# Layer-1 SSD input projection (B1): wide two-stream matmuls, four rotating PSUM banks and folded evacuation

A Trainium2 kernel in raw Bass, reviewed for correctness before it was run.

## The reference

~~~python
import math
import jax, jax.numpy as jnp
from jax import lax
import numpy as np
D_MODEL = 2048
BATCH = 1
SEQ = 256
DEPTH = 2
N_MIXERS = 2
N_LAYERS_A = (DEPTH + 1) // 2
N_LAYERS_B = DEPTH // 2
NORM_EPS = 1e-6
PLE_DIM = 256
D_FF = -(-8 * D_MODEL // (3 * 256)) * 256
LRU_WIDTH = D_MODEL
LRU_HEADS = 8
LRU_BLOCK = LRU_WIDTH // LRU_HEADS
CONV_WIDTH = 4
LRU_C = 8.0
SSD_EXPAND = 2
SSD_INNER = SSD_EXPAND * D_MODEL
SSD_HEAD_DIM = 64
SSD_HEADS = SSD_INNER // SSD_HEAD_DIM
SSD_GROUPS = 8
SSD_HEADS_PER_GROUP = SSD_HEADS // SSD_GROUPS
SSD_STATE = 128
SSD_CHUNK = 128
SSD_CONV_DIM = SSD_INNER + 2 * SSD_GROUPS * SSD_STATE
SSD_IN_DIM = SSD_INNER + SSD_CONV_DIM + SSD_HEADS
SSD_NORM_GROUP = SSD_INNER // SSD_GROUPS
kernel_name = "hybrid_rglru_ssd_swiglu_ple"
def rmsnorm(x, g):
    xf = x.astype(jnp.float32)
    y = xf * lax.rsqrt(jnp.mean(xf * xf, axis=-1, keepdims=True) + NORM_EPS)
    return (y * g.astype(jnp.float32)).astype(x.dtype)
def causal_dwconv(x, w, b):
    W = w.shape[0]
    S = x.shape[1]
    xp = jnp.pad(x, ((0, 0), (W - 1, 0), (0, 0)))
    y = b + xp[:, 0:S] * w[0]
    for k in range(1, W):
        y = y + xp[:, k:k + S] * w[k]
    return y
def _lin_combine(c1, c2):
    a1, b1 = c1
    a2, b2 = c2
    return (a1 * a2, a2 * b1 + b2)
def rglru_mixer(u, w_in, conv_w, conv_b, w_gate_r, b_gate_r, w_gate_i, b_gate_i, lam, w_out):
    bsz, S, _ = u.shape
    xy = u @ w_in
    xr, yg = jnp.split(xy, 2, axis=-1)
    yg = jax.nn.gelu(yg, approximate=True)
    xr = causal_dwconv(xr, conv_w, conv_b)
    xb = xr.reshape(bsz, S, LRU_HEADS, LRU_BLOCK)
    r = jax.nn.sigmoid(jnp.einsum('bshi,hij->bshj', xb, w_gate_r) + b_gate_r).reshape(bsz, S, LRU_WIDTH)
    i = jax.nn.sigmoid(jnp.einsum('bshi,hij->bshj', xb, w_gate_i) + b_gate_i).reshape(bsz, S, LRU_WIDTH)
    log_a = -LRU_C * r.astype(jnp.float32) * jax.nn.softplus(-lam.astype(jnp.float32))
    a = jnp.exp(log_a)
    mult = jnp.sqrt(-jnp.expm1(2.0 * log_a))
    bterm = mult * (i * xr).astype(jnp.float32)
    _, hs = lax.associative_scan(_lin_combine, (a, bterm), axis=1)
    y = hs.astype(u.dtype) * yg
    return y @ w_out
def segsum(x):
    T = x.shape[-1]
    cs = jnp.cumsum(x, axis=-1)
    diff = cs[..., :, None] - cs[..., None, :]
    mask = jnp.tril(jnp.ones((T, T), dtype=bool))
    return jnp.where(mask, diff, -jnp.inf)
def ssd_scan(x, dt, A, Bm, Cm):
    b, S, H, P = x.shape
    L = SSD_CHUNK
    nc = S // L
    G, E, N = SSD_GROUPS, SSD_HEADS_PER_GROUP, SSD_STATE
    X = (x * dt[..., None]).reshape(b, nc, L, G, E, P)
    Adt = (A * dt).reshape(b, nc, L, G, E).transpose(0, 3, 4, 1, 2)
    Bc = Bm.reshape(b, nc, L, G, N)
    Cc = Cm.reshape(b, nc, L, G, N)
    A_cs = jnp.cumsum(Adt, axis=-1)
    Lmat = jnp.exp(segsum(Adt))
    CB = jnp.einsum('bclgn,bcsgn->bgcls', Cc, Bc)
    scores = CB[:, :, None] * Lmat
    y_diag = jnp.einsum('bgecls,bcsgep->bclgep', scores, X)
    decay_states = jnp.exp(A_cs[..., -1:] - A_cs)
    states = jnp.einsum('bclgn,bgecl,bclgep->bcgepn', Bc, decay_states, X)
    states = jnp.concatenate([jnp.zeros_like(states[:, :1]), states], axis=1)
    chunk_tot = jnp.pad(A_cs[..., -1], ((0, 0), (0, 0), (0, 0), (1, 0)))
    decay_chunk = jnp.exp(segsum(chunk_tot))
    states_in = jnp.einsum('bgezc,bcgepn->bzgepn', decay_chunk, states)[:, :-1]
    y_off = jnp.einsum('bclgn,bcgepn,bgecl->bclgep', Cc, states_in, jnp.exp(A_cs))
    return (y_diag + y_off).reshape(b, S, H, P)
def ssd_mixer(u, w_in, conv_w, conv_b, dt_bias, a_log, d_skip, norm_g, w_out):
    b, S, _ = u.shape
    G, N = SSD_GROUPS, SSD_STATE
    zxbcdt = u @ w_in
    z = zxbcdt[..., :SSD_INNER]
    xbc = zxbcdt[..., SSD_INNER:SSD_INNER + SSD_CONV_DIM]
    dt = zxbcdt[..., SSD_INNER + SSD_CONV_DIM:]
    xbc = jax.nn.silu(causal_dwconv(xbc, conv_w, conv_b))
    xs = xbc[..., :SSD_INNER].reshape(b, S, SSD_HEADS, SSD_HEAD_DIM).astype(jnp.float32)
    Bm = xbc[..., SSD_INNER:SSD_INNER + G * N].reshape(b, S, G, N).astype(jnp.float32)
    Cm = xbc[..., SSD_INNER + G * N:].reshape(b, S, G, N).astype(jnp.float32)
    dt = jax.nn.softplus(dt.astype(jnp.float32) + dt_bias.astype(jnp.float32))
    A = -jnp.exp(a_log.astype(jnp.float32))
    y = ssd_scan(xs, dt, A, Bm, Cm)
    y = y + d_skip.astype(jnp.float32)[:, None] * xs
    y = y.reshape(b, S, SSD_INNER) * jax.nn.silu(z.astype(jnp.float32))
    yg = y.reshape(b, S, SSD_GROUPS, SSD_NORM_GROUP)
    yg = yg * lax.rsqrt(jnp.mean(yg * yg, axis=-1, keepdims=True) + NORM_EPS)
    y = (yg.reshape(b, S, SSD_INNER) * norm_g.astype(jnp.float32)).astype(u.dtype)
    return y @ w_out
def swiglu(u, w_gate, w_up, w_down):
    return (jax.nn.silu(u @ w_gate) * (u @ w_up)) @ w_down
def setup_inputs(seed: int = 0) -> dict:
    key = jax.random.key(seed)
    ks = jax.random.split(key, 32)
    f32 = jnp.float32
    nrm = lambda k, shape, scale: jax.random.normal(k, shape, f32) * scale
    gain = lambda k, shape: 1.0 + 0.02 * jax.random.normal(k, shape, f32)
    x = jax.random.normal(ks[0], (BATCH, SEQ, D_MODEL), f32)
    p = jax.random.normal(ks[1], (DEPTH, BATCH, SEQ, PLE_DIM), f32)
    norm_mix_g = gain(ks[2], (DEPTH, D_MODEL))
    norm_ffn_g = gain(ks[3], (DEPTH, D_MODEL))
    norm_ple_g = gain(ks[4], (DEPTH, D_MODEL))
    final_norm_g = gain(ks[5], (D_MODEL,))
    a_w_in = nrm(ks[6], (N_LAYERS_A, D_MODEL, 2 * LRU_WIDTH), D_MODEL ** -0.5)
    a_conv_w = nrm(ks[7], (N_LAYERS_A, CONV_WIDTH, LRU_WIDTH), CONV_WIDTH ** -0.5)
    a_conv_b = nrm(ks[8], (N_LAYERS_A, LRU_WIDTH), 0.01)
    a_w_gate_r = nrm(ks[9], (N_LAYERS_A, LRU_HEADS, LRU_BLOCK, LRU_BLOCK), LRU_BLOCK ** -0.5)
    a_b_gate_r = nrm(ks[10], (N_LAYERS_A, LRU_HEADS, LRU_BLOCK), 0.01)
    a_w_gate_i = nrm(ks[11], (N_LAYERS_A, LRU_HEADS, LRU_BLOCK, LRU_BLOCK), LRU_BLOCK ** -0.5)
    a_b_gate_i = nrm(ks[12], (N_LAYERS_A, LRU_HEADS, LRU_BLOCK), 0.01)
    u_a = jax.random.uniform(ks[13], (N_LAYERS_A, LRU_WIDTH), f32, 0.9, 0.999)
    s_a = u_a ** (1.0 / LRU_C)
    a_lambda = jnp.log(s_a) - jnp.log1p(-s_a)
    a_w_out = nrm(ks[14], (N_LAYERS_A, LRU_WIDTH, D_MODEL), LRU_WIDTH ** -0.5)
    b_w_in = nrm(ks[15], (N_LAYERS_B, D_MODEL, SSD_IN_DIM), D_MODEL ** -0.5)
    b_conv_w = nrm(ks[16], (N_LAYERS_B, CONV_WIDTH, SSD_CONV_DIM), CONV_WIDTH ** -0.5)
    b_conv_b = nrm(ks[17], (N_LAYERS_B, SSD_CONV_DIM), 0.01)
    dt0 = jnp.exp(jax.random.uniform(ks[18], (N_LAYERS_B, SSD_HEADS), f32, math.log(1e-3), math.log(1e-1)))
    b_dt_bias = dt0 + jnp.log(-jnp.expm1(-dt0))
    b_a_log = jnp.log(jax.random.uniform(ks[19], (N_LAYERS_B, SSD_HEADS), f32, 1.0, 16.0))
    b_d_skip = 1.0 + 0.1 * jax.random.normal(ks[20], (N_LAYERS_B, SSD_HEADS), f32)
    b_norm_g = gain(ks[21], (N_LAYERS_B, SSD_INNER))
    b_w_out = nrm(ks[22], (N_LAYERS_B, SSD_INNER, D_MODEL), SSD_INNER ** -0.5)
    ffn_w_gate = nrm(ks[23], (DEPTH, D_MODEL, D_FF), D_MODEL ** -0.5)
    ffn_w_up = nrm(ks[24], (DEPTH, D_MODEL, D_FF), D_MODEL ** -0.5)
    ffn_w_down = nrm(ks[25], (DEPTH, D_FF, D_MODEL), D_FF ** -0.5)
    ple_w_proj = nrm(ks[26], (DEPTH, PLE_DIM, D_MODEL), PLE_DIM ** -0.5)
    ple_w_gate = nrm(ks[27], (DEPTH, D_MODEL, D_MODEL), D_MODEL ** -0.5)
    return {"x": x, "p": p, "norm_mix_g": norm_mix_g, "norm_ffn_g": norm_ffn_g,
            "norm_ple_g": norm_ple_g, "final_norm_g": final_norm_g,
            "a_w_in": a_w_in, "a_conv_w": a_conv_w, "a_conv_b": a_conv_b,
            "a_w_gate_r": a_w_gate_r, "a_b_gate_r": a_b_gate_r,
            "a_w_gate_i": a_w_gate_i, "a_b_gate_i": a_b_gate_i,
            "a_lambda": a_lambda, "a_w_out": a_w_out,
            "b_w_in": b_w_in, "b_conv_w": b_conv_w, "b_conv_b": b_conv_b,
            "b_dt_bias": b_dt_bias, "b_a_log": b_a_log, "b_d_skip": b_d_skip,
            "b_norm_g": b_norm_g, "b_w_out": b_w_out,
            "ffn_w_gate": ffn_w_gate, "ffn_w_up": ffn_w_up, "ffn_w_down": ffn_w_down,
            "ple_w_proj": ple_w_proj, "ple_w_gate": ple_w_gate}
def reference(x, p, norm_mix_g, norm_ffn_g, norm_ple_g, final_norm_g,
              a_w_in, a_conv_w, a_conv_b, a_w_gate_r, a_b_gate_r, a_w_gate_i, a_b_gate_i,
              a_lambda, a_w_out,
              b_w_in, b_conv_w, b_conv_b, b_dt_bias, b_a_log, b_d_skip, b_norm_g, b_w_out,
              ffn_w_gate, ffn_w_up, ffn_w_down, ple_w_proj, ple_w_gate):
    h = x
    for i in range(DEPTH):
        u = rmsnorm(h, norm_mix_g[i])
        j = i // N_MIXERS
        if i % N_MIXERS == 0:
            m = rglru_mixer(u, a_w_in[j], a_conv_w[j], a_conv_b[j], a_w_gate_r[j], a_b_gate_r[j],
                            a_w_gate_i[j], a_b_gate_i[j], a_lambda[j], a_w_out[j])
        else:
            m = ssd_mixer(u, b_w_in[j], b_conv_w[j], b_conv_b[j], b_dt_bias[j], b_a_log[j],
                          b_d_skip[j], b_norm_g[j], b_w_out[j])
        h = h + m
        h = h + swiglu(rmsnorm(h, norm_ffn_g[i]), ffn_w_gate[i], ffn_w_up[i], ffn_w_down[i])
        gate = jax.nn.sigmoid(rmsnorm(h, norm_ple_g[i]) @ ple_w_gate[i])
        h = h + gate * (p[i].astype(h.dtype) @ ple_w_proj[i])
    return rmsnorm(h, final_norm_g)
_drawn_inputs = setup_inputs
def setup_inputs(seed=0):
    import zlib
    import numpy as np
    out = dict(_drawn_inputs(seed))
    spreads = {}
    factors = {'norm_ffn_g': 3.036,
     'norm_ple_g': 64.0,
     'final_norm_g': 7.532,
     'a_b_gate_r': 40.772,
     'a_b_gate_i': 22.841,
     'b_conv_b': 6.804,
     'b_norm_g': 18.019}
    for name, (base, spread) in spreads.items():
        noise = np.random.default_rng([zlib.crc32(name.encode()), seed]).standard_normal(out[name].shape)
        drawn = base * np.exp(spread * noise) if base else spread * noise
        out[name] = __import__('jax').numpy.asarray(drawn.astype(out[name].dtype))
    for name, factor in factors.items():
        out[name] = (out[name] * factor).astype(out[name].dtype)
    return out
~~~

## The kernel before

This version passed the check below.

Parts that the change does not touch are left out, as marked.

~~~python
from contextlib import ExitStack
import concourse.bass as bass
from concourse import mybir
F32 = mybir.dt.float32
F32R = mybir.dt.float32r
ALU = mybir.AluOpType
ACT = mybir.ActivationFunctionType
P = 128
SEQ = 256
D = 2048
KT = D // P
EPS = 1e-6
ARENA = 11464
FF_TILES = 44
HALF = FF_TILES // 2
LRU_HEADS = 8
GROUPS = 8
HEADS = 64
GROUP_HEADS = HEADS // GROUPS
CHUNK = 128
RING = 4
LEAD = 3
BLOCK = P
PIECE = 8
LAST_HEAD = {0: (0, 1, 2), 1: (3, 4), 2: (5, 6), 3: (7,)}
WIDE = ("A2", "F1", "F2", "B2")
GELU_C = 0.7978845608028654
GELU_S = 0.044715 ** 0.5
BANKS4 = [2, 3, 0, 1]
BANKS2 = [0, 1]
GAINS = 7 * KT
A_PAR = 8
B_PAR = 38
def phase_table():
    t = [("A1", 0, 0, 4, [8] * 16, 8), ("A2", 0, 0, 4, [8] * 8, 4)]
    for layer in range(2):
        if layer == 1:
            for half in range(2):
                t.append(("B1", 1, half, 4, [8] * 20, 10))
                t.append(("B2", 1, half, 4, [8] * 8, 4))
        for half in range(2):
            t.append(("F1", layer, half, HALF // 2, [8] * 8, 4))
            t.append(("F2", layer, half, 4, [6, 5, 6, 5] * 4, 4))
        t.append(("PL", layer, 0, 8, [5, 5, 4, 4] * 2, 4))
    out, piece, group = [], 0, 0
    for name, layer, half, iters, widths, groups in t:
        out.append(dict(name=name, layer=layer, half=half, iters=iters, widths=widths, groups=groups,
                        piece0=piece, group0=group))
        piece += iters * len(widths)
        group += iters * groups
    return out
class Chain:
    def __init__(self, engine, semaphore):
        self.engine, self.semaphore, self.total = engine, semaphore, 0
        self.begin(0, 0)
    def begin(self, it, per_iteration):
        self.it, self.per, self.n = it, per_iteration, 0
    def mark(self, instruction):
        instruction.then_inc(self.semaphore, 1)
        self.n += 1
# ... lines 61 to 71 left out
def trunk(nc, t, out):
    with ExitStack() as ctx:
        def sb(name, shape, dt=F32):
            return ctx.enter_context(nc.sbuf_tensor(name, shape, dt))
        def sem(name):
            return ctx.enter_context(nc.semaphore(name))
        h = sb("h", [P, KT, SEQ])
        R = [sb(f"R{i}", [P, 2, HALF, SEQ], F32R) for i in range(2)]
        wraw = sb("wraw", [P, RING, PIECE * BLOCK])
        whi = sb("whi", [P, RING, PIECE * BLOCK], F32R)
        wlo = sb("wlo", [P, RING, PIECE * BLOCK], F32R)
        rinv = sb("rinv", [P, SEQ])
        rinvh = sb("rinvh", [P, SEQ])
        sumsq = sb("sumsq", [P, SEQ])
        square = sb("square", [P, SEQ])
# ... lines 87 to 138 left out
        bank = [ctx.enter_context(nc.psum_tensor(f"bank{i}", [P, 512], F32)) for i in range(8)]
        assert used[0] <= ARENA
        cs_dram = nc.dram_tensor("cs_rows", [HEADS, SEQ], F32, kind="Internal").ap()
# ... lines 142 to 180 left out
        def at(expr, n=1):
            return bass.ds(expr, n)
        def steps(engine, ph, body, chain, per):
            chain.close()
            body(0, True)
# ... lines 186 to 221 left out
        def _(sp):
# ... lines 223 to 226 left out
            for index, ph in enumerate(phases):
                src, widths, n = t[ph["name"] + str(ph["layer"])], ph["widths"], len(ph["widths"])
                src0 = ph["half"] * ph["iters"]
                def body(it, first, ph=ph, src=src, widths=widths, n=n, src0=src0, index=index):
                    at0 = 0
                    for q, w in enumerate(widths):
# ... lines 233 to 235 left out
                        sp.dma_start(wraw[:, q % RING, 0:w * BLOCK],
                                     src[at(it + src0), at0:at0 + P * w * BLOCK].rearrange("o (p c) -> (o p) c", p=P)
                                     ).then_inc(w_landed[q % RING], 16)
                        at0 += P * w * BLOCK
# ... lines 240 to 243 left out
                        if index == 0 and first and q == 3:
                            for dst, part in ((apar, "apar"), (bpar, "bpar"), (hpar, "hpar")):
                                sp.dma_start(dst[:], t[part]).then_inc(params_in, 16)
                        if ph["name"] == "A1" and q % 8 == 2:
                            head = it * 2 + q // 8
                            if not (first and q == 2):
                                sp.wait_ge(g_lo, head)
                            sp.dma_start(graw[:, 0:1024], t["gates"][at(head)].rearrange("o p c -> (o p) c")
                                         ).then_inc(g_landed, 16)
                        if ph["name"] == "B1" and q == (13 if first and ph["half"] == 0 else 10):
                            group = it + ph["half"] * 4
                            if first and ph["half"] == 0:
                                sp.wait_ge(cs_out, 16)
                            else:
                                sp.wait_ge(y_mm, group * 2)
                            sp.dma_start(csb, cs_dram[at(group * GROUP_HEADS, GROUP_HEADS), :]
# ... lines 260 to 264 left out
                            for e in range(2):
                                sp.dma_start(ebc[64 * e:64 * e + 64],
                                             cs_dram[at(group * GROUP_HEADS, GROUP_HEADS), CHUNK:SEQ]
                                             .rearrange("(j e) t -> e j t", e=2)[e:e + 1].broadcast_to([64, 4, CHUNK])
                                             ).then_inc(eb_in, 16)
                if ph["name"] == "F2" and ph["half"] == 1:
                    if ph["layer"] == 1:
                        sp.wait_ge(p_lo, 1)
                    sp.dma_start(praw, t["pT"][ph["layer"]]).then_inc(p_in, 16)
                if ph["name"] == "F2" and ph["half"] == 1 and ph["layer"] == 0:
                    sp.wait_ge(g_lo, LRU_HEADS)
                    sp.dma_start(graw, t["dtw"]).then_inc(g_landed, 16)
                body(0, True)
                with sp.Fori(1, ph["iters"]) as it:
                    body(it, False)
            for m in range(KT):
                sp.wait_ge(out_ready, m + 1)
                sp.dma_start(out[:, m, :], h[:, m, :]).then_inc(out_done[m % 2], 16)
            for s in out_done:
                sp.wait_ge(s, 16 * KT // 2)
        @block.tensor
        def _(pe):
            def three(dst, hi_w, lo_w, hi_x, lo_x, first, last):
                nc.tensor.matmul(dst, hi_w, hi_x, start=first, stop=False)
                nc.tensor.matmul(dst, hi_w, lo_x, start=False, stop=False)
                return nc.tensor.matmul(dst, lo_w, hi_x, start=False, stop=last)
            def piece(ph, it, q, blocks):
                p = it * len(ph["widths"]) + ph["piece0"] + q
                pe.wait_ge(w_lo, p + 1)
                for b, (before, dst, src, k, first, last) in enumerate(blocks):
                    for s, v in before:
                        pe.wait_ge(s, v)
                    cols = slice(b * BLOCK, (b + 1) * BLOCK)
                    if ph["name"] not in WIDE:
                        mm = three(dst[:, 0:SEQ], whi[:, q % RING, cols], wlo[:, q % RING, cols], src[:, 0, k, :],
                                   src[:, 1, k, :], first, last)
                        continue
                    nc.tensor.matmul(dst.rearrange("p (s t) -> p s t", s=2), whi[:, q % RING, cols], src[:, :, k, :],
                                     start=first, stop=False)
                    mm = nc.tensor.matmul(dst[:, 0:SEQ], wlo[:, q % RING, cols], src[:, 0, k, :], start=False, stop=last)
                mm.then_inc(w_used, 1)
            def free(ph, it, j):
                n = it * ph["groups"] + ph["group0"] + j
                return (bank_free, n + (1 if ph["name"] != "B1" else 3))
            def matmul_groups(ph, it, operand_ready):
                src, name = R[source(ph)], ph["name"]
                kts = {"F2": HALF}.get(name, KT)
                banks = BANKS2 if name == "B1" else BANKS4
                items = []
                if name in ("A2", "B2"):
                    for k0 in (0, KT // 2):
                        for j in range(4):
                            for k in range(k0, k0 + KT // 2):
                                before = [free(ph, it, j)] if k == 0 else []
                                if j == 0:
                                    before += operand_ready(k)
                                items.append((before, bank[banks[j]][:], src, k, k == 0, k == KT - 1))
                    return items
                for j in range(ph["groups"]):
                    if name == "PL" and j % 2:
                        for k in range(2):
                            items.append(([free(ph, it, j)] + [(p_lo, ph["layer"] + 1)] if k == 0 else [],
                                          bank[banks[j % 4]][:], src, 20 + k, k == 0, k == 1))
                        continue
                    for k in range(kts):
                        before = [free(ph, it, j)] if k == 0 else []
                        if j == 0:
                            before += operand_ready(k)
                        items.append((before, bank[banks[j % len(banks)]][:], src, k, k == 0, k == kts - 1))
                return items
            pe.wait_ge(const_done, 3)
            mids = 0
            for index, ph in enumerate(phases):
                name, norm = ph["name"], norm_of(ph)
                if name in ("A1", "F1", "PL", "B1"):
                    number = {("A1", 0): 0, ("F1", 0): 1, ("PL", 0): 2, ("B1", 1): 3, ("F1", 1): 4, ("PL", 1): 5}[
                        (name, ph["layer"])]
                    base, tiles, ready = 16 * number, KT, u_ready
                elif name == "A2":
                    base, tiles, ready = 0, KT, y_lo
                elif name == "B2":
                    base, tiles, ready = 16 * ph["half"], KT, yn_lo
                else:
                    base, tiles, ready = mids, HALF, mid_ready
                    mids += HALF
                ahead = {"A1": 1, "A2": KT // 2, "B2": KT // 2}.get(name, tiles - 4)
                def operand_ready(k, base=base, ready=ready, ahead=ahead):
                    if k == 0:
                        return [(ready, base + ahead)]
                    return [(ready, base + k + 1)] if k >= ahead else []
                def decay_products(base=base):
                    pe.wait_ge(g_lo, LRU_HEADS + 1)
                    for k in range(KT):
                        wr = R[1] if k < 8 else R[0]
                        c = slice((k % 8) * 128 % 256, (k % 8) * 128 % 256 + 128)
                        tile = 16 + (k % 8) // 2
                        mm = three(bank[7][:, 0:SEQ], wr[:, 0, tile, c], wr[:, 1, tile, c], R[1][:, 0, k, :],
                                   R[1][:, 1, k, :], k == 0, k == KT - 1)
                    mm.then_inc(dt_mm, 1)
                def decay_columns():
# ... lines 365 to 371 left out
                    nc.tensor.transpose(bank[5][:, 256:320], dt_dec, ident[0:HEADS, 0:HEADS]).then_inc(col_t, 1)
                def body(it, first, ph=ph, name=name, norm=norm, operand_ready=operand_ready):
                    items = matmul_groups(ph, it, operand_ready)
                    done = 0
                    for q, w in enumerate(ph["widths"]):
                        piece(ph, it, q, items[done:done + w])
                        done += w
                        if norm is not None and first and q == (3 if norm == 0 else 1):
                            pe.wait_ge(sumsq_done, sumsq_base(norm + 1))
                            if norm == 0:
                                pe.wait_ge(sumsq2_done, 1)
                                nc.tensor.matmul(bank[6][:, 0:SEQ], ones[:], sumsq2, start=True, stop=False)
                            nc.tensor.matmul(bank[6][:, 0:SEQ], ones[:], sumsq[:], start=norm != 0, stop=True
                                             ).then_inc(stats_done, 1)
                        if name == "B2" and first and q == 2:
                            group_stats(ph["half"] * 4 + 3)
                        if name == "B1" and ph["half"] == 0 and first:
                            if q == 1:
                                decay_products()
                            if q == 9:
                                decay_columns()
                        if name == "A1" and q % 8 == 7:
                            head = it * 2 + q // 8
                            pe.wait_ge(g_lo, head + 1)
# ... lines 396 to 407 left out
                            mm.then_inc(g_used, 1)
                        if name == "B1":
                            group = it + ph["half"] * 4
                            if q == 4 and not first:
# ... lines 412 to 461 left out
        def _(act):
# ... lines 463 to 465 left out
            def hi(ph_piece, q, w, early=False):
# ... lines 467 to 470 left out
                nc.scalar.activation(whi[:, slot, 0:w * BLOCK], wraw[:, slot, 0:w * BLOCK], ACT.Copy).then_inc(w_hi, 1)
            def softexp(n, dst, src):
                act.wait_ge(softexp_in, n)
                nc.scalar.activation(dst, src, ACT.Exp).then_inc(softexp_out, 1)
            def norm(k):
                act.wait_ge(var_done, k + 1)
                nc.scalar.activation(rinv[:], rinvh[:], ACT.Sqrt).then_inc(rinv_done, 1)
            act.wait_ge(gains_in, 16)
            for c in range(4):
# ... lines 480 to 486 left out
            for index, ph in enumerate(phases):
# ... lines 488 to 524 left out
                def gelu_square(head, hh):
                    act.wait_ge(bank_free, head * 4 + 8)
                    nc.scalar.activation(ge, yv[:, hh], ACT.Square, scale=GELU_S).then_inc(square_done, 1)
                def mult(head):
# ... lines 529 to 536 left out
                def chain_step(head, hh, s):
# ... lines 538 to 546 left out
                    elif s == 7:
                        lru_y(head, hh)
                def body(it, first, ph=ph, name=name, n=n, index=index):
                    last = isinstance(it, int) and it == ph["iters"] - 1
                    for q in range(n):
# ... lines 552 to 592 left out
                        if name == "F1":
                            f = it * 2 + ph["layer"] * FF_TILES + ph["half"] * HALF
                            g = it * 4 + ph["group0"] + 4
                            if q in (2, 6):
                                j = q // 4
                                act.wait_ge(bank_free, g + 2 * j + 1)
                                nc.scalar.activation(swi_t[:, j, :], swi_g[:, j, :], ACT.Tanh).then_inc(tanh_done, 1)
                            if q in (4, 7):
# ... lines 601 to 604 left out
                        if name == "PL" and q in (3, 7):
                            j = q // 4
                            g = it * 4 + ph["group0"] + 4
                            act.wait_ge(bank_free, g + 2 * j + 1)
                            nc.scalar.activation(swi_t[:, j, :], swi_g[:, j, :], ACT.Tanh).then_inc(ple_t, 1)
                        if name == "B1":
# ... lines 611 to 620 left out
                            if q % 2 == 0 and 2 <= q <= 12:
                                nt = q // 2 - 1
                                if nt == 0 and not very_first:
                                    act.wait_ge(y_read, group * 4)
                                act.wait_ge(bank_free, it * ph["groups"] + ph["group0"] + 4 + nt + 1)
                                nc.scalar.activation(ca[:, nt, :], cpad[:, nt % 2, 3:3 + SEQ], ACT.Identity,
                                                     bias=flat(bpar[:, at(group), nt * 5 + 4:nt * 5 + 5]),
                                                     scale=flat(bpar[:, at(group), nt * 5 + 3:nt * 5 + 4])
                                                     ).then_inc(tap_done, 1)
                            if q % 2 == 0 and 4 <= q <= 12 or q == 13:
                                nt = (q + 1) // 2 - 2
                                act.wait_ge(conv_done, group * 6 + nt + 1)
                                nc.scalar.activation(cth[:, nt % 2, :], ca[:, nt, :], ACT.Tanh).then_inc(conv_t, 1)
                            if q == 2 and not first:
                                y_square(group - 1)
# ... lines 636 to 657 left out
                def z_tanh(it, q, group, group0=ph["group0"]):
                    j = q // 2 - 6
                    act.wait_ge(bank_free, (it - (j == 3)) * 10 + group0 + 4 + q // 2 + 1)
                    nc.scalar.activation(cth[:, j % 2, :], zt[:, j, :], ACT.Tanh).then_inc(z_t, 1)
                def y_square(group):
                    act.wait_ge(yz_done, group * 4 + 4)
                    nc.scalar.activation(ysq, zt, ACT.Square).then_inc(ysq_done, 1)
                def group_rinv(group):
                    act.wait_ge(gvar_done, group + 1)
# ... lines 667 to 676 left out
        def _(dve):
            own = Chain(dve, dve_own)
            V = nc.vector
# ... lines 680 to 710 left out
            def norm(k):
                dve.wait_ge(stats_done, k + 1)
                own.link(V.tensor_scalar(rinvh[:], bank[6][:, 0:SEQ], 1.0 / D, EPS, ALU.mult, ALU.add))
                V.reciprocal(rinvh[:], rinvh[:]).then_inc(var_done, 1)
                dve.wait_ge(rinv_done, k + 1)
                own.link(V.tensor_scalar(rinvh[:], rinv[:], 0.5, None, ALU.mult))
# ... lines 717 to 755 left out
            for index, ph in enumerate(phases):
                name, n = ph["name"], len(ph["widths"])
                if name == "PL":
                    src = R[u_buf[("PL", ph["layer"])]]
                    dve.wait_ge(p_hi, ph["layer"] + 1)
                    V.tensor_tensor(src[:, 1, 20:22, :], praw.rearrange("p (k t) -> p k t", k=2),
                                    src[:, 0, 20:22, :].bitcast(F32), ALU.subtract).then_inc(p_lo, 1)
                if name == "B1" and ph["half"] == 0:
                    own.mark(V.memset(cpad, 0.0))
# ... lines 765 to 796 left out
                def flat(x):
                    return x.rearrange("p a t -> p (a t)")
                def fold(number, dst):
                    own.link(V.tensor_reduce(dst, bank[number][:].rearrange("p (s t) -> p t s", s=2), mybir.AxisListType.X, ALU.add))
                def conv(pad, dst, taps, bias, count, done):
# ... lines 802 to 832 left out
                def body(it, first, ph=ph, name=name, n=n, index=index):
                    last = isinstance(it, int) and it == ph["iters"] - 1
                    for q in range(n):
# ... lines 836 to 859 left out
                        if name == "A1":
# ... lines 861 to 867 left out
                            if group in (0, 1):
                                j = group
                                tile = head * 2 + j
                                row = xpad[:, j, 3:3 + SEQ]
                                V.tensor_tensor(row, bank[src][:, 0:SEQ], rinv[:], ALU.mult).then_inc(bank_free, 1)
                                dve.wait_ge(bank_free, g0 + hh * 4 + j + 1)
                                conv(xpad[:, j], xc[:, hh, j, :],
                                     lambda k, tile=tile: flat(apar[:, at(tile), k:k + 1]), flat(apar[:, at(tile), 4:5]),
                                     tile, xc_done)
                            if group in (2, 3):
                                if group == 2 and not first:
                                    dve.wait_ge(y_lo, head * 2 - 2)
                                row = yv[:, hh, s // 2 - 2, :]
                                V.tensor_tensor(row, bank[src][:, 0:SEQ], rinv[:], ALU.mult).then_inc(bank_free, 1)
                        if name in ("A2", "F2", "B2"):
                            per = n // 4
                            if q % per == per - 1 if name == "F2" else q >= 4:
                                j = q // per if name == "F2" else q - 4
                                m = it * 4 + j
                                dve.wait_ge(w_used, p + 1)
                                row = flat(h[:, at(m), :])
                                own.link(V.tensor_tensor(row, bank[BANKS4[j]][:, 0:SEQ], row, ALU.add))
                                V.tensor_tensor(row, bank[BANKS4[j]][:, SEQ:2 * SEQ], row, ALU.add).then_inc(bank_free, 1)
                                if next_norm(ph) is not None:
                                    dve.wait_ge(bank_free, g0 + j + 1)
                                    u_split(next_norm(ph), m, m + (next_norm(ph) - 1) * KT + 1, next_u(next_norm(ph)))
                        if name == "F1":
                            f = it * 2 + ph["layer"] * FF_TILES + ph["half"] * HALF
                            j = q // 4
                            if q in (1, 5):
                                dve.wait_ge(w_used, p + 1)
                                fold(BANKS4[2 * j], swi_g[:, j, :])
                                V.tensor_tensor(swi_g[:, j, :], swi_g[:, j, :], rinvh[:], ALU.mult).then_inc(bank_free, 1)
                            if q in (3, 7):
                                dve.wait_ge(tanh_done, f + j + 1)
                                own.mark(V.scalar_tensor_tensor(out=swi_g[:, j, :], in0=swi_t[:, j, :], scalar=1.0,
                                                                in1=swi_g[:, j, :], op0=ALU.add, op1=ALU.mult))
                            if q in (3, 7):
                                dve.wait_ge(w_used, p + 1)
                                if not (first and ph["layer"] == 0 and ph["half"] == 0):
                                    dve.wait_ge(mid_ready, f + j - 1)
                                fold(BANKS4[2 * j + 1], swi_u[:, j, :])
                                V.tensor_tensor(swi_u[:, j, :], swi_u[:, j, :], rinv[:], ALU.mult).then_inc(bank_free, 1)
                                dve.wait_ge(bank_free, g0 + 2 * j + 2)
                                own.need(own.latest())
                                V.tensor_tensor(swi_u[:, j, :], swi_g[:, j, :], swi_u[:, j, :], ALU.mult
                                                ).then_inc(mid_done, 1)
                        if name == "PL":
                            if q in (3, 7):
                                j = q // 4
                                dve.wait_ge(w_used, p + 1)
                                V.tensor_tensor(swi_g[:, j, :], bank[BANKS4[2 * j]][:, 0:SEQ], rinvh[:], ALU.mult
                                                ).then_inc(bank_free, 1)
                            if q in (4, 7):
                                j = 0 if q == 4 else 1
                                m = it * 2 + j
                                done = m + ph["layer"] * KT + 1
                                dve.wait_ge(ple_t, done)
                                V.scalar_tensor_tensor(out=swi_g[:, j, :], in0=swi_t[:, j, :], scalar=1.0,
                                                       in1=bank[BANKS4[2 * j + 1]][:, 0:SEQ], op0=ALU.add, op1=ALU.mult
                                                       ).then_inc(bank_free, 1)
                                dve.wait_ge(bank_free, g0 + 2 * j + 2)
                                V.scalar_tensor_tensor(out=flat(h[:, at(m), :]), in0=swi_g[:, j, :], scalar=0.5,
                                                       in1=flat(h[:, at(m), :]), op0=ALU.mult, op1=ALU.add
                                                       ).then_inc(h_done, 1)
                                if ph["layer"] == 0:
                                    dve.wait_ge(h_done, done)
                                    u_split(3, m, m + 2 * KT + 1, next_u(3))
                        if name == "B1":
                            group = it + ph["half"] * 4
                            very_first = first and ph["half"] == 0
                            if very_first:
                                decay_steps(q)
                            if q == 0 and not first:
                                z_silu(group - 1, 3)
                                group_y(group - 1)
                            if q == 5 and not first:
                                group_var(group - 1)
                            if q == 7 and not first:
                                group_norm(group - 1)
                            if q % 2 == 0 and 2 <= q <= 12:
                                nt = q // 2 - 1
                                dve.wait_ge(tap_done, group * 6 + nt + 1)
                                later_taps(cpad[:, nt % 2], ca[:, nt, :],
                                           lambda k, nt=nt, group=group: flat(bpar[:, at(group), nt * 5 + k:nt * 5 + k + 1]),
                                           conv_done)
                            if q % 2 == 0 and 4 <= q <= 12 or q == 13:
                                nt = (q + 1) // 2 - 2
                                dve.wait_ge(conv_t, group * 6 + nt + 1)
                                V.scalar_tensor_tensor(out=ca[:, nt, :], in0=cth[:, nt % 2, :], scalar=1.0,
                                                       in1=ca[:, nt, :], op0=ALU.add, op1=ALU.mult).then_inc(silu_done, 1)
                            if q % 2 == 1:
                                dve.wait_ge(w_used, p + 1)
                                src = bank[BANKS2[q // 2 % 2]][:, 0:SEQ]
                            if q % 2 == 1 and q < 12:
                                nt = q // 2
                                V.tensor_tensor(cpad[:, nt % 2, 3:3 + SEQ], src, rinv[:], ALU.mult).then_inc(bank_free, 1)
                            if q % 2 == 1 and q > 12:
                                j = q // 2 - 6
                                if j == 0 and not very_first:
                                    dve.wait_ge(yn_lo, group * 4)
                                V.tensor_tensor(zt[:, j, :], src, rinvh[:], ALU.mult).then_inc(bank_free, 1)
                            if q in (14, 16, 18):
                                z_silu(group, q // 2 - 7)
                            if q == 18:
                                dve.wait_ge(ebc_done, group + 1)
                                dve.wait_ge(carry_mm, group + 1)
                                own.mark(V.tensor_tensor(ebc.rearrange("p j t -> p (j t)"), bank[5][:],
                                                         ebc.rearrange("p j t -> p (j t)"), ALU.mult))
                            if q == 14:
                                dve.wait_ge(turned, group + 1)
                                own.mark(V.tensor_tensor(cbm, bank[4][:, 0:256].rearrange("p (c l) -> p c l", c=2),
                                                         causal[:].rearrange("p (c l) -> p c l", c=1)
                                                         .broadcast_to([P, 2, CHUNK]), ALU.mult))
                                own.mark(V.tensor_copy(btok, bank[4][:, 256:384]))
                                def by_head(x):
                                    return x.rearrange("p (e c) -> p e c", e=GROUP_HEADS)
                                def per_head(x):
                                    return x.rearrange("p (e c) -> p e c", c=1).broadcast_to([P, GROUP_HEADS, 64])
                                heads = at(group * GROUP_HEADS, GROUP_HEADS)
                                own.link(V.tensor_tensor(by_head(xtok[:, 0, :]), by_head(bank[5][:]), per_head(dtt[:, 0, heads]),
                                                         ALU.mult))
                                V.tensor_tensor(by_head(xdec), by_head(xtok[:, 0, :]), per_head(wdt[:, heads]),
                                                ALU.mult).then_inc(xdec_done, 1)
                                own.mark(V.tensor_tensor(by_head(xtok[:, 1, :]), by_head(bank[6][:]), per_head(dtt[:, 1, heads]),
                                                         ALU.mult))
                            if q in (15, 17):
                                h0 = 0 if q == 15 else 4
                                dve.wait_ge(exp_done, group * 4 + h0 // 2 + 2)
                                if q == 15:
                                    own.need(own.latest())
                                V.tensor_tensor(csb[:, h0:h0 + 4, :], csb[:, h0:h0 + 4, :],
                                                cbm.rearrange("p c l -> p (c l)").rearrange("p (e n) -> p e n", e=1)
                                                .broadcast_to([P, 4, SEQ]), ALU.mult).then_inc(sc_done, 1)
                def z_silu(group, j):
                    dve.wait_ge(z_t, group * 4 + j + 1)
                    own.mark(V.scalar_tensor_tensor(out=zt[:, j, :], in0=cth[:, j % 2, :], scalar=1.0,
                                                    in1=zt[:, j, :], op0=ALU.add, op1=ALU.mult))
                def group_y(group):
                    dsk = lambda j: flat(bpar[:, at(group), 30 + j:31 + j])
                    dve.wait_ge(y_mm, group * 2 + 2)
                    own.need(own.latest())
                    for j in range(4):
                        src = bank[6 if j < 2 else 4][:, (j % 2) * SEQ:(j % 2 + 1) * SEQ]
                        V.scalar_tensor_tensor(out=ca[:, 2 + j, :], in0=ca[:, 2 + j, :], scalar=dsk(j), in1=src,
                                               op0=ALU.mult, op1=ALU.add).then_inc(y_read, 1)
                    dve.wait_ge(y_read, group * 4 + 4)
                    V.tensor_tensor(ca[:, 2:6, CHUNK:SEQ], ca[:, 2:6, CHUNK:SEQ], ebc, ALU.add).then_inc(y_done_state, 1)
                    dve.wait_ge(y_done_state, group + 1)
                    for j in range(4):
                        V.tensor_tensor(zt[:, j, :], ca[:, 2 + j, :], zt[:, j, :], ALU.mult).then_inc(yz_done, 1)
                def group_var(group):
                    dve.wait_ge(gstat_mm, group + 1)
                    own.link(V.tensor_scalar(grms[:], bank[7][:, 0:SEQ], 1.0 / 512, EPS, ALU.mult, ALU.add))
                    V.reciprocal(grms[:], grms[:]).then_inc(gvar_done, 1)
                def group_norm(group):
                    dve.wait_ge(grinv_done, group + 1)
                    for j in range(4):
                        V.scalar_tensor_tensor(out=zt[:, j, :], in0=zt[:, j, :], scalar=flat(bpar[:, at(group), 34 + j:35 + j]),
                                               in1=grms[:], op0=ALU.mult, op1=ALU.mult).then_inc(yn_done, 1)
                steps(dve, ph, body, own, {"A1": 18, "B1": 22, "F1": 6, "PL": 0}.get(name, 4))
                own.close()
            dve.wait_ge(h_done, 2 * KT)
            V.tensor_tensor(swi_u[:, 0, :], h[:, KT - 1, :], h[:, KT - 1, :], ALU.mult).then_inc(last_square, 1)
            norm(6)
            for m in range(KT):
                V.scalar_tensor_tensor(out=h[:, m, :], in0=h[:, m, :], scalar=gains[:, 6 * KT + m:6 * KT + m + 1],
                                       in1=rinv[:], op0=ALU.mult, op1=ALU.mult).then_inc(out_ready, 1)
        @block.gpsimd
        def _(pool):
            G = nc.gpsimd
            own = Chain(pool, pool_own)
            G.memset(ones[:], 1.0).then_inc(const_done, 1)
            own.link(G.memset(ident[:], 0.0))
            own.link(G.memset(causal[:], 1.0))
            G.affine_select(out=ident[:], in_=ident[:], compare_op=ALU.not_equal, fill=1.0, base=0,
                            pattern=[[-1, P]], channel_multiplier=1).then_inc(const_done, 1)
            G.affine_select(out=causal[:], in_=causal[:], compare_op=ALU.is_ge, fill=0.0, base=0,
                            pattern=[[1, CHUNK]], channel_multiplier=-1).then_inc(const_done, 1)
            own.close(1)
            def flat(x):
                return x.rearrange("p a t -> p (a t)")
            def clear(norm):
                if norm:
                    pool.wait_ge(stats_done, norm)
                G.memset(sumsq[:], 0.0).then_inc(sumsq_done, 1)
            def add_square(norm, m):
                pool.wait_ge(sumsq_done, m + sumsq_base(norm) + 1)
                own.link(G.tensor_tensor(square[:], flat(h[:, at(m), :]), flat(h[:, at(m), :]), ALU.mult))
                G.tensor_tensor(sumsq[:], sumsq[:], square[:], ALU.add).then_inc(sumsq_done, 1)
            clear(0)
# ... lines 1059 to 1067 left out
            for index, ph in enumerate(phases):
                name = ph["name"]
                norm = next_norm(ph)
                if norm is not None:
                    clear(norm)
                if name == "A1":
                    def lru_split(head, hh):
                        for j in range(2):
# ... lines 1076 to 1204 left out
def kernel(**inputs):
# ... lines 1206 to 1211 left out
    t = {k: nc.dram_tensor(f"in_{k}", v.shape, F32, kind="ExternalInput").ap() for k, v in laid.items()}
    out = nc.dram_tensor("out_hT", (P, KT, SEQ), F32, kind="ExternalOutput").ap()
# ... lines 1214 to 1217 left out
~~~

## The change

The B1 projection joins the phases that stream the high and low halves of the activation through the array as one 512-column matmul. Each block then needs two matmul instructions instead of three. Its ten groups per trip now rotate over four PSUM banks instead of two, so the tensor engine can run further ahead of evacuation. VectorE adds the two halves of a bank with `fold` before applying the norm factor, and the bank-free thresholds and the per-trip count of VectorE's own chain are adjusted to match.

~~~diff
--- before.py
+++ after.py
@@ -22,13 +22,12 @@
 LEAD = 3
 BLOCK = P
 PIECE = 8
 LAST_HEAD = {0: (0, 1, 2), 1: (3, 4), 2: (5, 6), 3: (7,)}
-WIDE = ("A2", "F1", "F2", "B2")
+WIDE = ("A2", "F1", "F2", "B1", "B2")
 GELU_C = 0.7978845608028654
 GELU_S = 0.044715 ** 0.5
 BANKS4 = [2, 3, 0, 1]
-BANKS2 = [0, 1]
 GAINS = 7 * KT
 A_PAR = 8
 B_PAR = 38
 def phase_table():
@@ -304,34 +303,33 @@
                     mm = nc.tensor.matmul(dst[:, 0:SEQ], wlo[:, q % RING, cols], src[:, 0, k, :], start=False, stop=last)
                 mm.then_inc(w_used, 1)
             def free(ph, it, j):
                 n = it * ph["groups"] + ph["group0"] + j
-                return (bank_free, n + (1 if ph["name"] != "B1" else 3))
+                return (bank_free, n + (3 if ph["name"] == "B1" and j < 2 and not isinstance(it, int) else 1))
             def matmul_groups(ph, it, operand_ready):
                 src, name = R[source(ph)], ph["name"]
                 kts = {"F2": HALF}.get(name, KT)
-                banks = BANKS2 if name == "B1" else BANKS4
                 items = []
                 if name in ("A2", "B2"):
                     for k0 in (0, KT // 2):
                         for j in range(4):
                             for k in range(k0, k0 + KT // 2):
                                 before = [free(ph, it, j)] if k == 0 else []
                                 if j == 0:
                                     before += operand_ready(k)
-                                items.append((before, bank[banks[j]][:], src, k, k == 0, k == KT - 1))
+                                items.append((before, bank[BANKS4[j]][:], src, k, k == 0, k == KT - 1))
                     return items
                 for j in range(ph["groups"]):
                     if name == "PL" and j % 2:
                         for k in range(2):
                             items.append(([free(ph, it, j)] + [(p_lo, ph["layer"] + 1)] if k == 0 else [],
-                                          bank[banks[j % 4]][:], src, 20 + k, k == 0, k == 1))
+                                          bank[BANKS4[j % 4]][:], src, 20 + k, k == 0, k == 1))
                         continue
                     for k in range(kts):
                         before = [free(ph, it, j)] if k == 0 else []
                         if j == 0:
                             before += operand_ready(k)
-                        items.append((before, bank[banks[j % len(banks)]][:], src, k, k == 0, k == kts - 1))
+                        items.append((before, bank[BANKS4[j % 4]][:], src, k, k == 0, k == kts - 1))
                 return items
             pe.wait_ge(const_done, 3)
             mids = 0
             for index, ph in enumerate(phases):
@@ -957,17 +955,20 @@
                                 V.scalar_tensor_tensor(out=ca[:, nt, :], in0=cth[:, nt % 2, :], scalar=1.0,
                                                        in1=ca[:, nt, :], op0=ALU.add, op1=ALU.mult).then_inc(silu_done, 1)
                             if q % 2 == 1:
                                 dve.wait_ge(w_used, p + 1)
-                                src = bank[BANKS2[q // 2 % 2]][:, 0:SEQ]
+                                src = BANKS4[q // 2 % 4]
                             if q % 2 == 1 and q < 12:
                                 nt = q // 2
-                                V.tensor_tensor(cpad[:, nt % 2, 3:3 + SEQ], src, rinv[:], ALU.mult).then_inc(bank_free, 1)
+                                row = cpad[:, nt % 2, 3:3 + SEQ]
+                                fold(src, row)
+                                V.tensor_tensor(row, row, rinv[:], ALU.mult).then_inc(bank_free, 1)
                             if q % 2 == 1 and q > 12:
                                 j = q // 2 - 6
                                 if j == 0 and not very_first:
                                     dve.wait_ge(yn_lo, group * 4)
-                                V.tensor_tensor(zt[:, j, :], src, rinvh[:], ALU.mult).then_inc(bank_free, 1)
+                                fold(src, zt[:, j, :])
+                                V.tensor_tensor(zt[:, j, :], zt[:, j, :], rinvh[:], ALU.mult).then_inc(bank_free, 1)
                             if q in (14, 16, 18):
                                 z_silu(group, q // 2 - 7)
                             if q == 18:
                                 dve.wait_ge(ebc_done, group + 1)
@@ -1024,9 +1025,9 @@
                     dve.wait_ge(grinv_done, group + 1)
                     for j in range(4):
                         V.scalar_tensor_tensor(out=zt[:, j, :], in0=zt[:, j, :], scalar=flat(bpar[:, at(group), 34 + j:35 + j]),
                                                in1=grms[:], op0=ALU.mult, op1=ALU.mult).then_inc(yn_done, 1)
-                steps(dve, ph, body, own, {"A1": 18, "B1": 22, "F1": 6, "PL": 0}.get(name, 4))
+                steps(dve, ph, body, own, {"A1": 18, "B1": 32, "F1": 6, "PL": 0}.get(name, 4))
                 own.close()
             dve.wait_ge(h_done, 2 * KT)
             V.tensor_tensor(swi_u[:, 0, :], h[:, KT - 1, :], h[:, KT - 1, :], ALU.mult).then_inc(last_square, 1)
             norm(6)
~~~

## The check

The check is the build for the chip, then a run in the instruction-level simulator with its race detector on. The run must end, and the outputs must be finite and agree with the reference within bounds. The ways it can end:

A. it passes
B. a data race: two accesses to the same memory (SBUF, PSUM or DRAM) that nothing orders, a PSUM bank conflict among them
C. a semaphore race: a wait that different increments can meet, or an increment or clear that is not ordered with a wait and can change what the wait sees
D. deadlock or hang: instructions wait on each other for ever, whether the build finds the cycle, the simulator stops, or the run times out
E. NaN or inf turns up in an output or on the way
F. wrong values: finite, but they differ from the reference by more than the check allows
G. a read of memory that was never written or still holds another tile's data, or an access out of bounds
H. the build refuses the kernel: no space, an operand or instruction that the hardware rules do not allow, or a check of the builder such as low-precision accumulation
I. the chip stops the program with an error

## The review, before the run

**Bank rotation, the riskiest area.** The waits elsewhere show that `bank_free` has a baseline of 4: `z_tanh` waits for `group0 + 4 + q // 2 + 1`. Global group g has therefore been evacuated once `bank_free >= g + 5`. A wait of n+1 proves group n-4 is free, and n+3 proves group n-2 is free.

B1 has ten groups on `BANKS4 = [2, 3, 0, 1]`. Groups j=0..9 use banks 2,3,0,1,2,3,0,1,2,3. Ten is not a multiple of four, so every boundary has to be checked.

- Inside a trip, j>=4 follows n-4, and n+1 is right.
- From trip to trip, j=0 follows the previous j=8 and j=1 follows j=9, both n-2. The new `free` gives n+3 when `it` is a loop register. Groups j=2 and j=3 follow n-6, which is safe. This assumes that PE's later trips all run in a register loop, as SP's do.
- From PL into B1 half 0, and from B2 half 0 into B1 half 1, the predecessor has four groups per trip, so the distance is 4 and n+1 is right.
- From B1 into B2 the distance is 2, but `free` returns n+1 because the name is "B2".

With G = B2's `group0`:
- B2 j=0 writes bank 2, last used by B1's group G-2 (j=8). It needs `bank_free >= G+3` and waits for G+1.
- B2 j=1 writes bank 3, last used by G-1 (j=9). It needs G+4 and waits for G+2, which proves only j=7.

The old code was exact here. Its j=8 and j=9 sat in banks 0 and 1, which B2 reaches at j=2 and j=3 with waits G+3 and G+4.

**Can another wait close that gap?**
- B2's operand wait is `yn_lo >= 16*half + 8`. That covers only the first two groups of the half, normalised by the third trip, so it says nothing about the fourth trip's last z tiles.
- `w_lo` gates the pieces. With `LEAD = 3`, the split of B2 piece 1 (bank 3) belongs near VectorE's step q=18. The j=9 fold is at q=19. If another engine makes the split, it orders even less.
- `sc_done` from q=17 may order j=8 if PE's hidden y products wait on it. It precedes j=9's fold in VectorE's order, so it cannot cover bank 3.
- `group_stats` in B2 is called after piece 2, which is too late.

B2 piece 1 begins with a `start=True` matmul into bank 3. `fold(src, zt[:, j, :])` for j=3 reads that bank, and no visible wait orders the two. In time the fold probably wins, since PE has piece 0 to run first, so values might come out right. A detector that follows ordering should still object. The Trainium skill's page on PSUM says the hardware does not arbitrate between engines on one bank and quadrant, so software must order them.

**Evacuation.** `fold` links through `own`, and the following multiply increments `bank_free`, so a free signal follows the read. `cpad` and `zt` are overwritten at the same steps as before. The `yn_lo` wait precedes the new z fold. ACT's tap and tanh still wait on the multiply's increment. Safe.

**Chain count.** Six convolution folds and four z folds add ten marks, and 22 + 10 = 32. `own.need(own.latest())` at q=15 now lands on a later mark, which also covers `cbm`. Safe.

**Matmul shape and numerics.** The output is 2×256 = 512 fp32, one bank. `start` is set only at k=0 of the first matmul, and the low-weight product accumulates into columns 0:256. The sum holds the same three products as before. F1 already uses this form.

**Other banks.** The visible B1 side work uses banks 4 to 7. Hidden PE lines could use 2 or 3, which would be another conflict, but nothing shown does.

**Deadlock.** The n+3 waits name groups PE has already issued, and VectorE evacuates them without waiting for the next group. Safe.

**Least trust.** The B1→B2 handover in `free`, bank 3 above all.

A 0.15, B 0.73, C 0.02, D 0.03, E 0.01, F 0.03, G 0.01, H 0.02, I 0.00

Forecast: B.

## The result

The version failed with a data race.

~~~text
PsumBankConflict: PSUM bank conflict (core 0): PE WRITE(bank3) and the earlier DVE READ(bank3) both use PSUM bank 3, partitions 0-31, and nothing orders them: the earlier instruction is DVE instruction #1557 and engine PE is only synchronized with DVE instructions through #1553. Two engines may not access one 2048-byte PSUM bank within the same 32-partition quadrant at the same time, reads included and whether or not their bytes overlap (here partitions 0-127 on DVE and 0-127 on PE): the bank is one single-ported RAM per partition and the hardware does not arbitrate. On trn2 the NEFF runs to completion and NRT reports TRAINIUM_NC_ERROR_TYPE_PSUM_COLLISION (NRT_EXEC_COMPLETED_WITH_ERR, code 1004), a colliding read can return corrupted data and a colliding Activation or DVE write is mostly dropped; measured for every pairing of a PE write, an Activation read or write and a DVE read or write in one block, clean across quadrants and across banks. Order the two with a semaphore wait, or put them on different banks. (neuron-cc's scheduler fences such pairs, in a pass concourse does not run; Tile serializes the accesses to each PSUM bank.)
Prior Instruction I-16885 : DVE TensorReduce wait:S[w_used]>=544 out=[dt.float32@arena_set+9480:[[11464, 128], [1, 256]]] in=[dt.float32@bank3_set:[[512, 128], [1, 256], [256, 2]]] op=AluOpType.add axis=AxisListType.X  update:S[dve_own]++1
Current Instruction I-6407 :  PE Matmult wait:S[bank_free]>=242 out=[dt.float32@bank3_set:[[512, 128], [1, 512]]] in=[dt.float32r@R0_set:[[11264, 128], [5632, 2], [1, 256]], dt.float32r@whi_set+1024:[[4096, 128], [1, 128]]] start_tensor_calc=True stop_tensor_calc=False tile_size=(128, 128) tile_position=(0, 0) 
~~~

## The repair

A later version passed the same check. Against the failing version:

~~~diff
--- before.py
+++ after.py
@@ -298,19 +298,20 @@
                         mm = three(dst[:, 0:SEQ], whi[:, q % RING, cols], wlo[:, q % RING, cols], src[:, 0, k, :],
                                    src[:, 1, k, :], first, last)
                         continue
                     nc.tensor.matmul(dst.rearrange("p (s t) -> p s t", s=2), whi[:, q % RING, cols], src[:, :, k, :],
                                      start=first, stop=False)
                     mm = nc.tensor.matmul(dst[:, 0:SEQ], wlo[:, q % RING, cols], src[:, 0, k, :], start=False, stop=last)
                 mm.then_inc(w_used, 1)
             def free(ph, it, j):
                 n = it * ph["groups"] + ph["group0"] + j
-                return (bank_free, n + (3 if ph["name"] == "B1" and j < 2 and not isinstance(it, int) else 1))
+                near = j < 2 and (ph["name"] == "B1" and not isinstance(it, int) or ph["name"] == "B2" and isinstance(it, int))
+                return (bank_free, n + (3 if near else 1))
             def matmul_groups(ph, it, operand_ready):
                 src, name = R[source(ph)], ph["name"]
                 kts = {"F2": HALF}.get(name, KT)
                 items = []
                 if name in ("A2", "B2"):
                     for k0 in (0, KT // 2):
                         for j in range(4):
                             for k in range(k0, k0 + KT // 2):
                                 before = [free(ph, it, j)] if k == 0 else []
~~~

## Why

The fault lies in `free`, together with the new rotation. B1 now places its groups with `bank[BANKS4[j % 4]][:]`, where `BANKS4 = [2, 3, 0, 1]`. A trip has ten groups, so j=8 lands in bank 2 and j=9 in bank 3. B2 starts again at `bank[BANKS4[j]][:]`, so its j=0 and j=1 take banks 2 and 3, each only two groups after their last use.

The changed line is:

`return (bank_free, n + (3 if ph["name"] == "B1" and j < 2 and not isinstance(it, int) else 1))`

It gives the stricter wait only to B1's later trips. B2 gets n+1, which is enough only at a distance of four groups or more.

**Matching the message.** The phase table gives B1 half 0 `group0` 200 and `piece0` 464, with four trips of 10 groups and 20 pieces. B2 half 0 therefore starts at group 240 and piece 544.

- The PE instruction waits on `S[bank_free]>=242`, which is n+1 with n = 241, so it is B2 j=1 in its first trip. The operand `whi_set+1024` is ring slot 1 and the start flag is set, which fits the first block of piece q=1.
- The DVE instruction waits on `S[w_used]>=544`. That is p+1 for piece 464 + 3·20 + 19 = 543, the last piece of B1 half 0. Step q=19 has j=3 there, so this is `fold(src, zt[:, j, :])` for group 239, with `src = BANKS4[9 % 4]`, bank 3.

The wait `group0 + 4 + q // 2 + 1` in `z_tanh` shows that group g is evacuated at `bank_free >= g + 5`. A value of 242 proves group 237 (j=7), but bank 3 needs 244. No other signal closed the gap: the tool says PE is synchronized with DVE only through #1553, and the fold is #1557.

The version before was exact here. B1 ended in banks 0 and 1, which B2 reaches only at j=2 and j=3 with waits of 243 and 244.

**The repair.** The added clause `ph["name"] == "B2" and isinstance(it, int)` gives n+3 to B2's j=0 and j=1 in the first trip. The waits become 243 and 244. For bank 3, 244 is the increment on the multiply that follows the fold. This is a real ordering of the write behind the read, so it cures the fault and does not merely silence the check. In half 1, B2 begins at group 296 and the same clause raises 297 and 298 to 299 and 300. The B1 clause is unchanged, and the later version passed.

**What has no part in it.** The wide matmul form, the multiplies after the folds and the chain count of 32 are kept by the repair. The conflict needs only the rotation and the low threshold.

**What stays open.** Bank 2 had the same shortfall (241 against 243), yet the report names bank 3, although B2 issues j=0 first. Some other signal may have ordered the j=8 fold, and the `sc_done` increment at q=17 is a candidate. The PE lines that would show it are left out. Whether j=0 needs the stricter wait was not run by itself. The report of the failing run says nothing of half 1. No output values are shown, so it is unknown whether they would have differed.

## On a chip

It can do harm if the two accesses meet in time. The Trainium skill's page on PSUM says the hardware does not arbitrate between two engines on one bank and quadrant, that the run ends with status 1004, and that colliding reads mostly get wrong data. Nothing shown settles whether they would overlap on a chip, since PE has piece 0 of B2 to run between the last B1 block and this write.

## The review in hindsight

The review named the cause, the place and the letter. The step that decided it was following the rotation across the phase boundary and not only inside B1: "B2 j=1 writes bank 3, last used by G-1 (j=9). It needs G+4 and waits for G+2". With G = 240 those are the 244 that was needed and the 242 in the message.

It then looked for another signal that could cover the pair (`yn_lo`, `w_lo`, `sc_done`, `group_stats`) and found none for bank 3. Its distinction between the banks agrees with the report: `sc_done` "may order j=8" but "cannot cover bank 3". The placing of the B2 piece 1 split near q=18 rests on lines left out above; the message, with PE synchronized with DVE only through #1553, agrees that PE's `w_lo` wait for that piece did not order the fold at #1557. No real flaw shows.

## What to carry to other kernels

When the number of banks in a rotation changes, recompute the reuse distance at every boundary: inside a trip, from trip to trip, and from each phase into the next. If the group count of a trip is not a multiple of the bank count, the next phase may start on a bank used only two groups earlier, and a threshold written for a distance of four is then too low. Check the threshold in the phase that reuses the bank as well as in the phase that was edited.
